# A change to a kernel

A Trainium2 kernel in Tile. Each change is traced through the code before it is run; then its result is given, and at the end why.

## The inputs

From the reference program:

~~~python
D_MODEL = 1024
BATCH = 1
SEQ = 2048
DEPTH = 2
N_A_LAYERS = DEPTH // 2
N_B_LAYERS = DEPTH - N_A_LAYERS
EPS = 1e-6
CHUNK = 128
A_WIDTH = 2 * D_MODEL
A_GROUP_WIDTH = 256
A_GROUPS = A_WIDTH // A_GROUP_WIDTH
HEAD_DIM = 128
DILATED_GROUPS = ((128, 1), (512, 4), (2048, 16))
N_GROUPS = len(DILATED_GROUPS)
Q_HEADS_PER_GROUP = D_MODEL // HEAD_DIM
KV_HEADS_PER_GROUP = 2
Q_PER_KV = Q_HEADS_PER_GROUP // KV_HEADS_PER_GROUP
N_Q_HEADS = N_GROUPS * Q_HEADS_PER_GROUP
N_KV_HEADS = N_GROUPS * KV_HEADS_PER_GROUP
B_WIDTH = Q_HEADS_PER_GROUP * HEAD_DIM
BAND = 128
kernel_name = "yoco_gmlp_dilated_hybrid"
_drawn_inputs = setup_inputs
def setup_inputs(seed: int = 0) -> dict:
    key = jax.random.key(seed)
    ks = jax.random.split(key, 24)
    nrm = lambda k, shape, sc: jax.random.normal(k, shape, jnp.float32) * sc
    D = D_MODEL
    return {
        "x": nrm(ks[0], (BATCH, SEQ, D), 1.0),
        "c": nrm(ks[1], (BATCH, D), 1.0),
        "a_ada_w": nrm(ks[2], (N_A_LAYERS, D, 3 * D), 0.5 * D ** -0.5),
        "a_ada_b": nrm(ks[3], (N_A_LAYERS, 3 * D), 0.01),
        "a_norm_g": 1.0 + nrm(ks[4], (N_A_LAYERS, D), 0.05),
        "a_w_in": nrm(ks[5], (N_A_LAYERS, D, 3 * A_WIDTH), D ** -0.5),
        "a_sgu_g": 1.0 + nrm(ks[6], (N_A_LAYERS, A_WIDTH), 0.05),
        "a_w_spatial": nrm(ks[7], (N_A_LAYERS, A_GROUPS, CHUNK, CHUNK), 0.5 * CHUNK ** -0.5),
        "a_b_spatial": 1.0 + nrm(ks[8], (N_A_LAYERS, A_GROUPS, CHUNK), 0.01),
        "a_w_out": nrm(ks[9], (N_A_LAYERS, A_WIDTH, D), A_WIDTH ** -0.5),
        "kv_ada_w": nrm(ks[10], (D, 2 * D), 0.5 * D ** -0.5),
        "kv_ada_b": nrm(ks[11], (2 * D,), 0.01),
        "kv_norm_g": 1.0 + nrm(ks[12], (D,), 0.05),
        "w_kv": nrm(ks[13], (D, 2 * N_KV_HEADS * HEAD_DIM), D ** -0.5),
        "k_norm_g": 1.0 + nrm(ks[14], (HEAD_DIM,), 0.05),
        "b_ada_w": nrm(ks[15], (N_B_LAYERS, D, 3 * D), 0.5 * D ** -0.5),
        "b_ada_b": nrm(ks[16], (N_B_LAYERS, 3 * D), 0.01),
        "b_norm_g": 1.0 + nrm(ks[17], (N_B_LAYERS, D), 0.05),
        "b_w_in": nrm(ks[18], (N_B_LAYERS, D, N_Q_HEADS * HEAD_DIM + B_WIDTH), D ** -0.5),
        "b_q_norm_g": 1.0 + nrm(ks[19], (N_B_LAYERS, HEAD_DIM), 0.05),
        "b_w_out": nrm(ks[20], (N_B_LAYERS, B_WIDTH, D), B_WIDTH ** -0.5),
    }
def setup_inputs(seed=0):
    import zlib
    import numpy as np
    out = dict(_drawn_inputs(seed))
    spreads = {}
    factors = {'a_ada_b': 8.0,
     'a_norm_g': 5.043,
     'a_sgu_g': 8.0,
     'a_b_spatial': 8.0,
     'kv_ada_b': 8.0,
     'kv_norm_g': 8.0,
     'k_norm_g': 8.0,
     'b_ada_b': 8.0,
     'b_norm_g': 8.0,
     'b_q_norm_g': 8.0}
    for name, (base, spread) in spreads.items():
        noise = np.random.default_rng([zlib.crc32(name.encode()), seed]).standard_normal(out[name].shape)
        drawn = base * np.exp(spread * noise) if base else spread * noise
        out[name] = __import__('jax').numpy.asarray(drawn.astype(out[name].dtype))
    for name, factor in factors.items():
        out[name] = (out[name] * factor).astype(out[name].dtype)
    return out
~~~

## The kernel

This version passes the check below. Parts that the changes do not touch are left out, as marked.

~~~python
from contextlib import ExitStack
import numpy as np
import concourse.bacc as bacc
import concourse.bass as bass
import concourse.tile as tile
from concourse import mybir
from concourse.bass_utils import run_bass_kernel_spmd
from concourse.masks import make_identity
from concourse._compat import with_exitstack
F32 = mybir.dt.float32
F32R = mybir.dt.float32r
AF = mybir.ActivationFunctionType
ALU = mybir.AluOpType
AX = mybir.AxisListType
P = 128
D = 1024
S = 2048
AW = 2048
NQ = 4
TPQ = 4
QT = TPQ * P
NT = S // P
KT = D // P
EPS = 1e-6
NH = 24
DIL = (1, 4, 16)
BIG = 1.0e30
@with_exitstack
def trunk(ctx, tc, out, x, c, a_ada_w, a_ada_b, a_norm_g, a_w_in, a_sgu_g, a_w_spatial,
          a_b_spatial, a_w_out, kv_ada_w, kv_ada_b, kv_norm_g, w_kv, k_norm_g, b_ada_w,
          b_ada_b, b_norm_g, b_w_in, b_q_norm_g, b_w_out, dbg=None):
    nc = tc.nc
    x = x[0]
    out = out[0]
    a_w_in = a_w_in[0]
    a_w_out = a_w_out[0]
    b_w_in = b_w_in[0]
    b_w_out = b_w_out[0]
    cp = ctx.enter_context(tc.tile_pool(name="cp", bufs=1))
    big = ctx.enter_context(tc.tile_pool(name="big", bufs=6))
    wp = ctx.enter_context(tc.tile_pool(name="wp", bufs=9))
# ... lines 42 to 48 stand in the diff
    ps = ctx.enter_context(tc.tile_pool(name="ps", bufs=4, space=bass.MemoryType.PSUM))
    dp = ctx.enter_context(tc.tile_pool(name="dp", bufs=1, space=bass.MemoryType.DRAM))
    x1d = dp.tile([S, D], F32, name="x1d")
    kvd = dp.tile([S, 3, 512], F32, name="kvd")
    qd = [dp.tile([S, D], F32, name=f"qd{g}") for g in range(3)]
    od = [dp.tile([S, D], F32, name=f"od{g}") for g in range(3)]
    std = [dp.tile([S, 16], F32, name=f"std{g}") for g in range(3)]
    zd = dp.tile([S, D], F32, name="zd")
    gd = dp.tile([2, D], F32, name="gd")
    fillers = []
    def fill(n):
        for _ in range(n):
            if not fillers:
                return
            g = fillers.pop(0)
            try:
                next(g)
                fillers.append(g)
            except StopIteration:
                pass
    rate = [0, 0]
    def tick():
        rate[1] += rate[0]
        n = int(rate[1])
        rate[1] -= n
        fill(n)
    def drain():
        while fillers:
            fill(1)
    def evt(name, dt=F32):
        return ep.tile([P, 512], dt, tag="ev", name=name)
    def pst(name, tag="a"):
        return ps.tile([P, 512], F32, tag=tag, name=name)
    ident = cp.tile([P, P], F32, name="ident")
    make_identity(nc, ident)
    ones = cp.tile([P, 1], F32, name="ones")
    nc.vector.memset(ones, 1.0)
    mhalf = cp.tile([P, 16], F32, name="mhalf")
    nc.vector.memset(mhalf, -0.5)
    vec = evt("vec")
# ... lines 89 to 95 stand in the diff
        n = r.shape[0] // P
        nc.sync.dma_start(vec[o:o + n, 0:P], r.rearrange("(k p) -> k p", p=P))
        off.append(o)
        o += n
    pv = pst("pv")
    nc.tensor.transpose(pv[:, 0:P], vec[:, 0:P], ident)
    cols = cp.tile([P, P], F32, name="cols")
# ... lines 103 to 109 stand in the diff
    dist = cp.tile([P, 256], F32, name="dist")
    nc.gpsimd.iota(dist, pattern=[[-1, 256]], base=P, channel_multiplier=1,
                   allow_small_or_imprecise_dtypes=True)
    nc.gpsimd.affine_select(dist, dist, pattern=[[-1, 256]], compare_op=ALU.is_ge,
# ... lines 114 to 159 stand in the diff
        return t
    def rstd_of(ssq, n, width, nm):
        t = sp.tile([P, 16], F32, tag="rs", name=nm)
        nc.gpsimd.tensor_scalar(t[:, 0:n], ssq, 1.0 / width, EPS, ALU.mult, ALU.add)
# ... lines 164 to 182 stand in the diff
        nc.tensor.matmul(pt, lh, u[:, 0, :], start=first, stop=False)
        nc.tensor.matmul(pt, lh, u[:, 1, :], start=False, stop=False)
        nc.tensor.matmul(pt, ll, u[:, 0, :], start=False, stop=last)
    def dense(hs, w, n0, nm, evac):
        pts = {}
        for kh, (hh, hl) in enumerate(hs):
            us = wunits(w, kh * KT, n0, f"{nm}_{kh}_")
            for pr in range(2):
                for t in (2 * pr, 2 * pr + 1):
                    if kh == 0:
                        pts[t] = pst(f"pd_{nm}_{t}", "d")
                for k in range(KT):
                    for t in (2 * pr, 2 * pr + 1):
                        sl = slice(t * P, (t + 1) * P)
                        mm3(pts[t], hh[:, k, sl], hl[:, k, sl], us[k],
                            kh == 0 and k == 0, kh == len(hs) - 1 and k == KT - 1)
                for t in (2 * pr, 2 * pr + 1):
# ... lines 200 to 205 stand in the diff
        sq = sp.tile([P, 16], F32, tag="sq", name=f"sq_{nm}")
        for h in range(n):
            j = evt(f"sqj_{nm}{h}")
            nc.scalar.activation(j, src[:, h * 512:(h + 1) * 512], AF.Square,
                                 accum_out=sq[:, h:h + 1])
        if n > 1:
# ... lines 212 to 219 stand in the diff
                    nc.tensor.transpose(pt[:, kk, i * P:(i + 1) * P],
# ... lines 221 to 227 stand in the diff
                                            ALU.mult, ALU.add)
                nc.scalar.activation(hh[:, k2:k2 + 2, tok], h, AF.Copy)
                nc.gpsimd.tensor_tensor(hl[:, k2:k2 + 2, tok], h,
                                        hh[:, k2:k2 + 2, tok].bitcast(F32), ALU.subtract)
# ... lines 232 to 323 stand in the diff
            nc.sync.dma_start(xt, x[(Q * TPQ + t) * P:(Q * TPQ + t + 1) * P, :])
            xts.append(xt)
        hk = (bigr(f"hkh{Q}"), bigr(f"hkl{Q}"))
        hb = (bigr(f"hbh{Q}"), bigr(f"hbl{Q}"))
        for n in range(2):
            gb = bcast(gd[0:1, n * 512:(n + 1) * 512], f"ga{Q}{n}")
            def ev(t, pt, n=n, gb=gb):
                s_ = slice(n * 512, (n + 1) * 512)
                tmp = evt(f"xo{Q}_{n}_{t}")
                nc.vector.tensor_tensor(tmp, pt, gb, ALU.mult)
                nc.gpsimd.tensor_tensor(xts[t][:, s_], xts[t][:, s_], tmp, ALU.add)
                if n == 1:
                    tt = Q * TPQ + t
                    nc.sync.dma_start(x1d[tt * P:(tt + 1) * P, :], xts[t])
                    normalise(xts[t], f"b{tt}")
                    if t % 2 == 1:
                        norm_T(xts[t - 1:t + 1], t // 2, [hk + affk, hb + affb], f"b{Q}_{t}_")
            dense(yT, a_w_out, n * 512, f"o{Q}{n}", ev)
        return hk, hb
    def head_norm_store(pt, nh, nm):
        w = nh * P
        sq = evt(f"hs_{nm}")
        nc.scalar.activation(sq[:, 0:w], pt[:, 0:w], AF.Square)
        s4 = sp.tile([P, 16], F32, tag="sq", name=f"s4_{nm}")
        nc.vector.tensor_reduce(s4[:, 0:nh], sq[:, 0:w].rearrange("p (h d) -> p h d", d=P),
                                AX.X, ALU.add)
        r = rstd_of(s4[:, 0:nh], nh, P, f"hr_{nm}")
        nc.vector.tensor_tensor(sq[:, 0:w].rearrange("p (h d) -> p h d", d=P),
# ... lines 352 to 358 stand in the diff
            return kvd[rows(t), g0:g0 + n // 2, :].rearrange(
                "p g (h two d) -> p g h two d", h=2, two=2)[:, :, :, part, :]
        def ev0(t, pt):
            kt = head_norm_store(pt, 4, f"k0{Q}_{t}").rearrange("p (g h d) -> p g h d", g=2, h=2)
            for g in range(2):
                nc.sync.dma_start(kvs(t, g, 2, 0)[:, 0], kt[:, g])
        def ev1(t, pt):
            kt = head_norm_store(pt, 2, f"k1{Q}_{t}")
            nc.scalar.activation(kt[:, 256:512], pt[:, 256:512], AF.Copy)
            kt = kt.rearrange("p (g h d) -> p g h d", g=2, h=2)
            nc.sync.dma_start(kvs(t, 2, 2, 0)[:, 0], kt[:, 0])
            nc.sync.dma_start(kvs(t, 0, 2, 1)[:, 0], kt[:, 1])
        def ev2(t, pt):
            vt = evt(f"v2{Q}_{t}")
            nc.scalar.activation(vt, pt, AF.Copy)
            vt = vt.rearrange("p (g h d) -> p g h d", g=2, h=2)
            for g in range(2):
                nc.sync.dma_start(kvs(t, 1 + g, 2, 1)[:, 0], vt[:, g])
        for n, ev in enumerate((ev0, ev1, ev2)):
            dense([hk], w_kv, n * 512, f"kv{Q}{n}", ev)
        for n in (4, 5, 2, 3, 0, 1):
            if Q == NQ - 1 and n == 2:
                fillers.append(attend([(2, b) for b in range(16)]))
                rate[0] = 5.4
            def ev(t, pt, n=n):
                qt = head_norm_store(pt, 4, f"q{n}{Q}_{t}")
# ... lines 385 to 390 stand in the diff
                nc.sync.dma_start(zd[rows(t), n * 512:(n + 1) * 512], zt)
            dense([hb], b_w_in, 3 * D + n * 512, f"z{Q}{n}b", ev)
    stat = [cp.tile([P, 16, 16], F32, name=f"stat{g}") for g in range(3)]
    ecnt = [0]
    def blk_rows(t, g, b):
        if g == 0:
            return t[b * P:(b + 1) * P]
        if g == 1:
            n, r = divmod(b, 4)
            v = t.rearrange("(n i r) w -> n r i w", n=4, r=4) if len(t.shape) == 2 else \
                t.rearrange("(n i r) g w -> n r i g w", n=4, r=4)
            return v[n, r]
        v = t.rearrange("(i r) w -> r i w", r=16) if len(t.shape) == 2 else \
            t.rearrange("(i r) g w -> r i g w", r=16)
        return v[b]
    def evac_copy(dst, src):
        ecnt[0] += 1
        if ecnt[0] % 2:
            nc.vector.tensor_copy(dst, src)
        else:
            nc.scalar.activation(dst, src, AF.Copy)
    def geom(g, b):
        prev = None if g == 2 or (g == 0 and b == 0) or (g == 1 and b < 4) else b - (1, 4)[g]
        nk = 1 if prev is None else 2
        return prev, nk, 4 // nk
    def att_kv(g, b):
        prev, nk, _ = geom(g, b)
        kv = xp.tile([P, 2, 512], F32, tag="xin", name=f"kv{g}_{b}")
        if prev is not None:
            nc.sync.dma_start(kv[:, 0, :], blk_rows(kvd, g, prev)[:, g, :])
        nc.sync.dma_start(kv[:, nk - 1, :], blk_rows(kvd, g, b)[:, g, :])
# ... lines 422 to 426 left out
    def att_1(u):
        g, b, kh = u["id"]
        _, nk, _ = geom(g, b)
        if kh == 0:
            pk = pst(f"pk{g}_{b}").rearrange("p (h b j) -> p h b j", h=2, b=2)
            for h in range(2):
                for j in range(nk):
                    nc.tensor.transpose(pk[:, h, j, :], u["kv"][:, j, h, 0, :], ident)
            kT = ap_.tile([P, 2, 2, P], F32, tag="kT", name=f"kT{g}_{b}")
            evac_copy(kT[:, :, 0:nk, :], pk[:, :, 0:nk, :])
            u["kT"] = kT
        pq = pst(f"pq{g}_{b}_{kh}")
        for h in range(4):
            nc.tensor.transpose(pq[:, h * P:(h + 1) * P], u["qt"][:, h * P:(h + 1) * P], ident)
        qT = ap_.tile([P, 512], F32, tag="qT", name=f"qT{g}_{b}_{kh}")
        nc.scalar.activation(qT, pq, AF.Copy, scale=gqk[:, 0:1])
        u["qT"] = qT
    def att_2(u):
        g, b, kh = u["id"]
        _, nk, hp = geom(g, b)
        w = nk * P
        u["pr"] = []
        for c in range(nk):
            psc = pst(f"ps{g}_{b}_{kh}{c}").rearrange("p (h j) -> p h j", h=hp)
            pr = ap_.tile([P, hp, w], F32, tag="pr", name=f"pr{g}_{b}_{kh}{c}")
            c0 = kh * 4 + c * hp
            mneg = stat[g][:, b, c0:c0 + hp]
            lsum = stat[g][:, b, 8 + c0:8 + c0 + hp]
            for i in range(hp):
                h = c * hp + i
                nc.tensor.matmul(psc[:, i, :], u["qT"][:, h * P:(h + 1) * P],
                                 u["kT"][:, kh, 0:nk, :].rearrange("p b j -> p (b j)"),
                                 start=True, stop=True)
                slope = 2.0 ** (-8.0 * (g * 8 + kh * 4 + h + 1) / NH)
                nc.vector.scalar_tensor_tensor(pr[:, i, :], dist[:, 256 - w:256], slope * DIL[g],
                                               psc[:, i, :], ALU.mult, ALU.subtract)
            nc.vector.tensor_reduce(mneg, pr, AX.X, ALU.min)
            for i in range(hp):
                nc.scalar.activation(pr[:, i, :], pr[:, i, :], AF.Exp, bias=mneg[:, i:i + 1],
                                     scale=-1.0, accum_out=lsum[:, i:i + 1])
            u["pr"].append(pr)
    def att_3(u):
        g, b, kh = u["id"]
        _, nk, hp = geom(g, b)
        u["pT"] = []
        for c in range(nk):
            pp = pst(f"pp{g}_{b}_{kh}{c}").rearrange("p (h j q) -> p h j q", h=hp, j=nk)
            for i in range(hp):
                for j in range(nk):
                    nc.tensor.transpose(pp[:, i, j, :], u["pr"][c][:, i, j * P:(j + 1) * P], ident)
            pT = ap_.tile([P, hp, nk, P], F32, tag="pT", name=f"pT{g}_{b}_{kh}{c}")
            evac_copy(pT, pp)
            u["pT"].append(pT)
    def att_4(u):
        g, b, kh = u["id"]
        _, nk, hp = geom(g, b)
        po = pst(f"po{g}_{b}_{kh}")
        for h in range(4):
            for j in range(nk):
                nc.tensor.matmul(po[:, h * P:(h + 1) * P], u["pT"][h // hp][:, h % hp, j, :],
                                 u["kv"][:, j, kh, 1, :], start=j == 0, stop=j == nk - 1)
        ot = evt(f"ot{g}_{b}_{kh}")
        evac_copy(ot, po)
        nc.sync.dma_start(blk_rows(od[g], g, b)[:, kh * 512:(kh + 1) * 512], ot)
    def attend(blocks):
        us = [{"id": (g, b, kh)} for g, b in blocks for kh in range(2)]
        def load(i):
            if i < len(us):
                g, b, kh = us[i]["id"]
                if kh == 0:
                    us[i]["kv"] = us[i + 1]["kv"] = att_kv(g, b)
                us[i]["qt"] = att_q(g, b, kh)
        load(0)
        for i in range(len(us) + 3):
            for k, st in ((3, att_4), (2, att_3), (1, att_2), (0, att_1)):
                if 0 <= i - k < len(us):
                    if k == 0:
                        load(i + 1)
                        if i % 2:
                            us[i]["kT"] = us[i - 1]["kT"]
                    st(us[i - k])
                    yield
    def local_blocks(Q):
        return [(g, b) for b in range(4 * Q, 4 * Q + 4) for g in (0, 1)]
    def finish():
        wo = []
        for n in range(2):
            wh = big.tile([P, KT, 512], F32R, tag="big", name=f"woh{n}")
            wl = big.tile([P, KT, 512], F32R, tag="big", name=f"wol{n}")
            for kk in range(0, KT, 2):
                raw = rp.tile([P, 2, 512], F32, tag="raw", name=f"rawo{n}{kk}")
                nc.sync.dma_start(raw, b_w_out[kk * P:(kk + 2) * P, n * 512:(n + 1) * 512]
                                  .rearrange("(k p) n -> p k n", p=P))
                nc.scalar.activation(wh[:, kk:kk + 2, :], raw, AF.Copy)
                nc.gpsimd.tensor_tensor(wl[:, kk:kk + 2, :], raw,
                                        wh[:, kk:kk + 2, :].bitcast(F32), ALU.subtract)
            wo.append((wh, wl))
        gb = [bcast(gd[1:2, n * 512:(n + 1) * 512], f"gb{n}") for n in range(2)]
        sw = wp.tile([P, 4, 16, 16], F32, tag="w", name="sw")
        st = [sw[:, g] for g in range(3)]
        mn, den = sw[:, 3, :, 0:8], sw[:, 3, :, 8:16]
        def weights(t0, t1):
            for g in range(3):
# ... lines 530 to 532 left out
                elif g == 1:
# ... lines 534 to 536 left out
                elif t0 == 0:
                    nc.sync.dma_start(std[g].rearrange("(i r) c -> i r c", r=16), stat[g])
            ts_ = slice(t0, t1)
# ... lines 540 to 544 left out
            for g in range(3):
                e = st[g][:, ts_, 0:8]
                nc.vector.tensor_tensor(e, m_, e, ALU.subtract)
                nc.scalar.activation(e, e, AF.Exp)
                l = st[g][:, ts_, 8:16]
                nc.vector.tensor_tensor(l, l, e, ALU.mult)
                if g == 0:
                    nc.vector.tensor_copy(d_, l)
                else:
                    nc.vector.tensor_tensor(d_, d_, l, ALU.add)
            nc.vector.reciprocal(d_, d_)
            for g in range(3):
                e = st[g][:, ts_, 0:8]
                nc.vector.tensor_tensor(e, e, d_, ALU.mult)
        weights(0, NT - TPQ)
        fillers.append(attend(local_blocks(NQ - 1)))
        rate[0] = 3.6
        for t in range(NT):
            if t == NT - TPQ - 2:
                drain()
                weights(NT - TPQ, NT)
            rw = slice(t * P, (t + 1) * P)
            og = [wp.tile([P, D], F32, tag="w", name=f"og{t}_{g}") for g in range(3)]
# ... lines 568 to 570 left out
            for h in range(8):
                hs = slice(h * P, (h + 1) * P)
                nc.scalar.activation(y[:, hs], y[:, hs], AF.Copy, scale=st[0][:, t, h:h + 1])
            for g in (1, 2):
                for h in range(8):
                    hs = slice(h * P, (h + 1) * P)
                    nc.vector.scalar_tensor_tensor(y[:, hs], og[g][:, hs], st[g][:, t, h:h + 1],
                                                   y[:, hs], ALU.mult, ALU.add)
            zt = wp.tile([P, D], F32, tag="w", name=f"zt{t}")
            nc.sync.dma_start(zt, zd[rw, :])
            nc.gpsimd.tensor_tensor(y, y, zt, ALU.mult)
            yb = big.tile([P, 2, KT, P], F32R, tag="big", name=f"yb{t}")
            for q in range(2):
                py = pst(f"pyb{t}_{q}").rearrange("p (k t) -> p k t", k=4)
                for kk in range(4):
                    nc.tensor.transpose(py[:, kk, :], y[:, (q * 4 + kk) * P:(q * 4 + kk + 1) * P], ident)
                ks = slice(q * 4, q * 4 + 4)
                nc.scalar.activation(yb[:, 0, ks, :], py, AF.Copy)
                nc.vector.tensor_tensor(yb[:, 1, ks, :], py, yb[:, 0, ks, :].bitcast(F32), ALU.subtract)
            for n in range(2):
                ns = slice(n * 512, (n + 1) * 512)
                xr = evt(f"xr1{t}_{n}")
                nc.sync.dma_start(xr, x1d[rw, ns])
                pt = pst(f"pf{t}_{n}", "d")
                wh, wl = wo[n]
                for k in range(KT):
                    nc.tensor.matmul(pt, yb[:, 0, k, :], wh[:, k, :], start=k == 0, stop=False)
                    nc.tensor.matmul(pt, yb[:, 0, k, :], wl[:, k, :], start=False, stop=False)
                    nc.tensor.matmul(pt, yb[:, 1, k, :], wh[:, k, :], start=False, stop=k == KT - 1)
                o_ = evt(f"of{t}_{n}")
                nc.vector.tensor_tensor(o_, pt, gb[n], ALU.mult)
                nc.gpsimd.tensor_tensor(o_, o_, xr, ALU.add)
                nc.sync.dma_start(out[rw, ns], o_)
# ... lines 604 to 631 stand in the diff
        "a_b_spatial", "a_w_out", "kv_ada_w", "kv_ada_b", "kv_norm_g", "w_kv", "k_norm_g",
        "b_ada_w", "b_ada_b", "b_norm_g", "b_w_in", "b_q_norm_g", "b_w_out")
_OUTS = (((1, S, D), np.float32),)
def kernel(**inputs):
    arrays = {f"in_{n}_dram": np.asarray(inputs[n]) for n in _INS}
    nc = bacc.Bacc("TRN2", target_bir_lowering=False, num_devices=1)
    ins = [nc.dram_tensor(f"in_{n}_dram", np.asarray(inputs[n]).shape,
                          mybir.dt.from_np(np.asarray(inputs[n]).dtype),
                          kind="ExternalInput").ap() for n in _INS]
    outs = [nc.dram_tensor(f"out_{i}_dram", shape, mybir.dt.from_np(np.dtype(dt)),
                           kind="ExternalOutput").ap() for i, (shape, dt) in enumerate(_OUTS)]
    with tile.TileContext(nc) as tc:
        trunk(tc, outs[0], *ins)
    r = run_bass_kernel_spmd(nc, [arrays], core_ids=[0])
    return r.results[0]["out_0_dram"]
~~~

## The check

Each version is built for the chip and then run in the instruction-level simulator with its race detector on. The run must end, and the outputs must be finite and agree with the reference within bounds. A version can fail by a data race, a semaphore race, a deadlock, NaN or inf, wrong values, a read of memory that it has not written, or a refusal by the build. The simulator fills memory that was never written with NaN and refuses most reads of bytes that still belong to an earlier tile. Tile gives a tile its slot at its first write; tiles of one tag take their slots in the order in which the code first writes them, while other ready work may be reordered; a deadlock over slots is found when the kernel is built.

## Change 1, to the kernel above

~~~diff
--- before.py
+++ after.py
@@ -42,7 +42,6 @@
     rp = ctx.enter_context(tc.tile_pool(name="rp", bufs=2))
     xp = ctx.enter_context(tc.tile_pool(name="xp", bufs=4))
     ep = ctx.enter_context(tc.tile_pool(name="ep", bufs=4))
-    vp = ctx.enter_context(tc.tile_pool(name="vp", bufs=1))
     bp = ctx.enter_context(tc.tile_pool(name="bp", bufs=2))
     sp = ctx.enter_context(tc.tile_pool(name="sp", bufs=4))
     ap_ = ctx.enter_context(tc.tile_pool(name="ap", bufs=2))
@@ -89,7 +88,7 @@
     nc.vector.memset(vec[:, 0:P], 0.0)
     rows = [c[0], a_norm_g[0], kv_norm_g, b_norm_g[0],
             a_ada_b[0, 0:2 * D], kv_ada_b, b_ada_b[0, 0:2 * D],
-            a_b_spatial[0].rearrange("g t -> (g t)"), k_norm_g, b_q_norm_g[0]]
+            a_sgu_g[0], k_norm_g, b_q_norm_g[0]]
     off = []
     o = 0
     for r in rows:
@@ -103,7 +102,10 @@
     nc.vector.tensor_copy(cols, pv[:, 0:P])
     sc = cp.tile([P, KT], F32, name="sc")
     nc.scalar.activation(sc, cols[:, off[0]:off[0] + KT], AF.Silu)
-    b_s = cols[:, off[7]:off[7] + 8]
+    sgu = cols[:, off[7]:off[7] + 16]
+    b_s = cp.tile([P, 8, P], F32, name="b_s")
+    nc.sync.dma_start(b_s, a_b_spatial.rearrange("o g t -> o (g t)").broadcast_to([P, 8 * P])
+                      .rearrange("p (g t) -> p g t", g=8))
     gqk = cp.tile([P, 1], F32, name="gqk")
     nc.vector.tensor_scalar(gqk, cols[:, off[8]:off[8] + 1], cols[:, off[9]:off[9] + 1],
                             float(P) ** -0.5, ALU.mult, ALU.mult)
@@ -114,46 +116,43 @@
                             fill=BIG, base=P, channel_multiplier=1)
     nc.gpsimd.affine_select(dist, dist, pattern=[[1, 256]], compare_op=ALU.is_ge,
                             fill=BIG, base=0, channel_multiplier=-1)
-    def ada_acc(res, w, c0, nm, fast=False):
-        acc = xp.tile([P, D], F32, tag="xin", name=f"acc_{nm}")
+    def ada_acc(res, w, c0, nm):
+        acc = evt(f"acc_{nm}")
         for k in range(KT):
-            if fast:
-                if k % 4 == 0:
-                    wt4 = big.tile([P, 4, D], F32, tag="big", name=f"aw_{nm}{k}")
-                wt = wt4[:, k % 4, :]
+            if k % 2 == 0:
+                wt = xp.tile([P, 2, 512], F32, tag="xin", name=f"aw_{nm}{k}")
+                nc.sync.dma_start(wt, w[k * P:(k + 2) * P, c0:c0 + 512].rearrange("(k p) n -> p k n", p=P))
+            if k == 0:
+                nc.vector.tensor_scalar(acc, wt[:, 0, :], sc[:, 0:1], None, ALU.mult)
             else:
-                wt = xp.tile([P, D], F32, tag="xin", name=f"aw_{nm}{k}")
-            nc.sync.dma_start(wt, w[k * P:(k + 1) * P, c0:c0 + D])
-            if k == 0:
-                nc.vector.tensor_scalar(acc, wt, sc[:, 0:1], None, ALU.mult)
-            else:
-                nc.vector.scalar_tensor_tensor(acc, wt, sc[:, k:k + 1], acc, ALU.mult, ALU.add)
-            yield
+                nc.vector.scalar_tensor_tensor(acc, wt[:, k % 2, :], sc[:, k:k + 1], acc, ALU.mult, ALU.add)
+            if k % 2:
+                yield
         res.append(acc)
-    def ada_col(dst, w, c0, bo, nm, fast=False):
-        res = []
-        yield from ada_acc(res, w, c0, nm, fast)
-        acc = res[0]
-        pc = pst(f"pc_{nm}")
-        for k in range(KT):
-            nc.tensor.matmul(pc[:, k:k + 1], acc[:, k * P:(k + 1) * P], ones, start=True, stop=True)
-        nc.vector.tensor_tensor(dst, pc[:, 0:KT], cols[:, bo:bo + KT], ALU.add)
-    def ada_affine(dst, w, bo, go, nm, fast=False):
-        yield from ada_col(dst[1], w, 0, bo, nm + "sh", fast)
-        yield from ada_col(dst[0], w, D, bo + KT, nm + "sc", fast)
+    def ada_col(dst, w, c0, bo, nm):
+        for h in range(2):
+            res = []
+            yield from ada_acc(res, w, c0 + h * 512, f"{nm}{h}")
+            pc = pst(f"pc_{nm}{h}")
+            for k in range(4):
+                nc.tensor.matmul(pc[:, k:k + 1], res[0][:, k * P:(k + 1) * P], ones, start=True, stop=True)
+            ks = slice(h * 4, h * 4 + 4)
+            nc.vector.tensor_tensor(dst[:, ks], pc[:, 0:4], cols[:, bo + h * 4:bo + h * 4 + 4], ALU.add)
+    def ada_affine(dst, w, bo, go, nm):
+        yield from ada_col(dst[1], w, 0, bo, nm + "sh")
+        yield from ada_col(dst[0], w, D, bo + KT, nm + "sc")
         nc.vector.scalar_tensor_tensor(dst[0], dst[0], 1.0, cols[:, go:go + KT], ALU.add, ALU.mult)
     def ada_gate(w, b, i, nm):
-        res = []
-        yield from ada_acc(res, w, 2 * D, nm)
-        acc = res[0]
-        row = xp.tile([1, D], F32, tag="xin", name=f"gr_{nm}")
-        nc.sync.dma_start(row, b[:, 2 * D:3 * D])
         for h in range(2):
+            res = []
+            cs = slice(h * 512, (h + 1) * 512)
+            yield from ada_acc(res, w, 2 * D + h * 512, f"{nm}{h}")
+            row = evt(f"gr_{nm}{h}")[0:1, :]
+            nc.sync.dma_start(row, b[:, 2 * D + h * 512:2 * D + (h + 1) * 512])
             pg = pst(f"pg_{nm}{h}")
-            nc.tensor.matmul(pg[0:1, :], ones, acc[:, h * 512:(h + 1) * 512], start=True, stop=True)
-            nc.vector.tensor_tensor(row[:, h * 512:(h + 1) * 512], pg[0:1, :],
-                                    row[:, h * 512:(h + 1) * 512], ALU.add)
-        nc.sync.dma_start(gd[i:i + 1, :], row)
+            nc.tensor.matmul(pg[0:1, :], ones, res[0], start=True, stop=True)
+            nc.vector.tensor_tensor(row, pg[0:1, :], row, ALU.add)
+            nc.sync.dma_start(gd[i:i + 1, cs], row)
     def bcast(src, nm):
         t = bp.tile([P, 512], F32, tag="bc", name=nm)
         nc.sync.dma_start(t, src.broadcast_to([P, 512]))
@@ -164,19 +163,21 @@
         nc.gpsimd.tensor_tensor(t[:, 0:n], t[:, 0:n], mhalf[:, 0:n], ALU.pow)
         return t
     wcnt = [0]
-    def wunits(w, k0, n0, nm):
+    def split(hi, lo, src):
+        nc.scalar.activation(hi, src, AF.Copy)
+        i = wcnt[0]
+        wcnt[0] += 1
+        e = nc.gpsimd if i % 4 == 3 else nc.vector
+        e.tensor_tensor(lo, src, hi.bitcast(F32), ALU.subtract)
+    def wunits(w, k0, n0, nm, nk=KT):
         us = []
-        for kk in range(0, KT, 2):
+        for kk in range(0, nk, 2):
             raw = rp.tile([P, 2, 512], F32, tag="raw", name=f"raw_{nm}{kk}")
             nc.sync.dma_start(
                 raw, w[(k0 + kk) * P:(k0 + kk + 2) * P, n0:n0 + 512].rearrange("(k p) n -> p k n", p=P))
             for j in range(2):
                 u = wp.tile([P, 2, 512], F32R, tag="w", name=f"w_{nm}{kk + j}")
-                nc.scalar.activation(u[:, 0, :], raw[:, j, :], AF.Copy)
-                i = wcnt[0]
-                wcnt[0] += 1
-                e = nc.gpsimd if i % 4 == 3 else nc.vector
-                e.tensor_tensor(u[:, 1, :], raw[:, j, :], u[:, 0, :].bitcast(F32), ALU.subtract)
+                split(u[:, 0, :], u[:, 1, :], raw[:, j, :])
                 us.append(u)
         return us
     def mm3(pt, lh, ll, u, first, last):
@@ -200,6 +201,25 @@
                     if kh == len(hs) - 1:
                         evac(t, pts[t])
                     tick()
+    def dense_f(hh, hl, w, n0, nm, evac):
+        pts = [pst(f"pd_{nm}_{i}", "d") for i in range(2)]
+        for kk in range(0, KT, 4):
+            raw = rp.tile([P, 4, 256], F32, tag="raw", name=f"raw_{nm}{kk}")
+            nc.sync.dma_start(
+                raw, w[kk * P:(kk + 4) * P, n0:n0 + 256].rearrange("(k p) n -> p k n", p=P))
+            for j in range(0, 4, 2):
+                u = wp.tile([P, 2, 2, 256], F32R, tag="w", name=f"w_{nm}{kk + j}")
+                split(u[:, 0], u[:, 1], raw[:, j:j + 2, :])
+                for k in (kk + j, kk + j + 1):
+                    for i in range(2):
+                        wh = u[:, 0, k % 2, i * P:(i + 1) * P]
+                        wl = u[:, 1, k % 2, i * P:(i + 1) * P]
+                        nc.tensor.matmul(pts[i], wh, hh[:, k, :], start=k == 0, stop=False)
+                        nc.tensor.matmul(pts[i], wh, hl[:, k, :], start=False, stop=False)
+                        nc.tensor.matmul(pts[i], wl, hh[:, k, :], start=False, stop=k == KT - 1)
+        for i in range(2):
+            evac(i, pts[i])
+            tick()
     def bigr(nm):
         return big.tile([P, KT, QT], F32R, tag="big", name=nm)
     def ssq_of(src, n, nm):
@@ -212,8 +232,9 @@
             nc.vector.tensor_reduce(sq[:, 15:16], sq[:, 0:n], AX.X, ALU.add)
             return sq[:, 15:16]
         return sq[:, 0:1]
-    def norm_T(xts, pr, outs, nm):
-        for k2 in range(0, KT, 2):
+    def norm_T(xts, pr, outs, nm, ks=range(0, KT, 2)):
+        tok = slice(pr * 256, pr * 256 + 256)
+        for k2 in ks:
             pt = pst(f"pt_{nm}{k2}").rearrange("p (k t) -> p k t", k=2)
             for kk in range(2):
                 for i in range(2):
@@ -221,7 +242,6 @@
                                         xts[i][:, (k2 + kk) * P:(k2 + kk + 1) * P], ident)
             for oi, (hh, hl, a, b) in enumerate(outs):
                 h = evt(f"h_{nm}{k2}_{oi}").rearrange("p (k t) -> p k t", k=2)
-                tok = slice(pr * 256, pr * 256 + 256)
                 for kk in range(2):
                     k = k2 + kk
                     nc.vector.tensor_scalar(h[:, kk, :], pt[:, kk, :], a[:, k:k + 1], b[:, k:k + 1],
@@ -232,92 +252,121 @@
     def normalise(xt, nm):
         r = rstd_of(ssq_of(xt, 2, nm), 1, D, f"r_{nm}")
         nc.vector.tensor_scalar(xt, xt, r[:, 0:1], None, ALU.mult)
-    wst = cp.tile([P, 8, 2, P], F32R, name="wst")
+    wst = cp.tile([P, 8, P], F32, name="wst")
     def spatial_weights():
         for g in range(8):
             ws = evt(f"ws{g}")
             nc.sync.dma_start(ws[:, 0:P], a_w_spatial[0, g])
             pw = pst(f"pw{g}")
             nc.tensor.transpose(pw[:, 0:P], ws[:, 0:P], ident)
-            nc.vector.tensor_copy(ws[:, P:2 * P], pw[:, 0:P])
-            nc.gpsimd.affine_select(ws[:, P:2 * P], ws[:, P:2 * P], pattern=[[1, P]],
+            nc.vector.tensor_copy(wst[:, g, :], pw[:, 0:P])
+            nc.gpsimd.affine_select(wst[:, g, :], wst[:, g, :], pattern=[[1, P]],
                                     compare_op=ALU.is_ge, fill=0.0, base=0, channel_multiplier=-1)
-            nc.scalar.activation(wst[:, g, 0, :], ws[:, P:2 * P], AF.Copy)
-            nc.vector.tensor_tensor(wst[:, g, 1, :], ws[:, P:2 * P],
-                                    wst[:, g, 0, :].bitcast(F32), ALU.subtract)
+    def load_x(t):
+        xt = xp.tile([P, D], F32, tag="xin", name=f"x_{t}")
+        nc.sync.dma_start(xt, x[t * P:(t + 1) * P, :])
+        return xt
     def load_hA(Q, aff):
         hA = (bigr(f"hAh{Q}"), bigr(f"hAl{Q}"))
         for pr in range(2):
-            xts = []
+            xts = [load_x(Q * TPQ + pr * 2 + i) for i in range(2)]
             for i in range(2):
-                t = Q * TPQ + pr * 2 + i
-                xt = xp.tile([P, D], F32, tag="xin", name=f"x_{t}")
-                nc.sync.dma_start(xt, x[t * P:(t + 1) * P, :])
-                normalise(xt, f"a{t}")
-                xts.append(xt)
+                normalise(xts[i], f"a{Q * TPQ + pr * 2 + i}")
             norm_T(xts, pr, [hA + aff], f"a{Q}_{pr}_")
         return hA
-    def layer_A(Q, hA, affk, affb):
+    def v_evac(Q, m, sqv, j):
+        def ev(t, pt):
+            mb = m[j // 2][:, t, (j % 2) * 512:(j % 2 + 1) * 512]
+            nc.scalar.activation(mb, pt, AF.Gelu_apprx_tanh)
+            jk = evt(f"jk{Q}_{j}_{t}")
+            nc.scalar.activation(jk, mb, AF.Square, accum_out=sqv[t][:, j:j + 1])
+        return ev
+    def v_tiles(Q):
         m = [big.tile([P, TPQ, D], F32, tag="big", name=f"m{Q}_{h}") for h in range(2)]
-        sqv = [sp.tile([P, 16], F32, tag="sq", name=f"sqv{Q}_{t}") for t in range(TPQ)]
-        def mblk(t, j):
-            return m[j // 2][:, t, (j % 2) * 512:(j % 2 + 1) * 512]
-        for j in range(4):
-            def ev(t, pt, j=j):
-                nc.scalar.activation(mblk(t, j), pt, AF.Gelu_apprx_tanh)
-                jk = evt(f"jk{Q}_{j}_{t}")
-                nc.scalar.activation(jk, mblk(t, j), AF.Square, accum_out=sqv[t][:, j:j + 1])
-            dense([hA], a_w_in, AW + j * 512, f"v{Q}{j}", ev)
-        rv = []
+        return m, [sp.tile([P, 16], F32, tag="sqv", name=f"sqv{Q}_{t}") for t in range(TPQ)]
+    def begin(aff):
+        w = a_ada_w[0]
+        xts = [load_x(t) for t in range(TPQ)]
+        hA = (bigr("hAh0"), bigr("hAl0"))
+        pts = [pst(f"pd_v00_{t}", "d") for t in range(TPQ)]
+        for c in range(4):
+            aw = big.tile([P, KT, 2, 256], F32, tag="big", name=f"aw{c}")
+            for h in range(2):
+                nc.sync.dma_start(aw[:, :, h, :], w[:, h * D + c * 256:h * D + (c + 1) * 256]
+                                  .rearrange("(k p) n -> p k n", p=P))
+            acc = evt(f"acc_a{c}").rearrange("p (h n) -> p h n", h=2)
+            for k in range(KT):
+                if k == 0:
+                    nc.vector.tensor_scalar(acc, aw[:, 0], sc[:, 0:1], None, ALU.mult)
+                else:
+                    nc.vector.scalar_tensor_tensor(acc, aw[:, k], sc[:, k:k + 1], acc, ALU.mult, ALU.add)
+            pc = pst(f"pc_a{c}")
+            for h in range(2):
+                for i in range(2):
+                    nc.tensor.matmul(pc[:, 2 * h + i:2 * h + i + 1], acc[:, h, i * P:(i + 1) * P], ones,
+                                     start=True, stop=True)
+            k2 = slice(2 * c, 2 * c + 2)
+            nc.vector.tensor_tensor(aff[1][:, k2], pc[:, 0:2],
+                                    cols[:, off[4] + 2 * c:off[4] + 2 * c + 2], ALU.add)
+            nc.vector.tensor_tensor(aff[0][:, k2], pc[:, 2:4],
+                                    cols[:, off[4] + KT + 2 * c:off[4] + KT + 2 * c + 2], ALU.add)
+            nc.vector.scalar_tensor_tensor(aff[0][:, k2], aff[0][:, k2], 1.0,
+                                           cols[:, off[1] + 2 * c:off[1] + 2 * c + 2], ALU.add, ALU.mult)
+            us = wunits(a_w_in, 2 * c, AW, f"v00_{c}", 2)
+            if c == 0:
+                for t in range(TPQ):
+                    normalise(xts[t], f"a{t}")
+            for pr in range(2):
+                norm_T(xts[2 * pr:2 * pr + 2], pr, [hA + aff], f"a0_{pr}_", (2 * c,))
+            for k in (2 * c, 2 * c + 1):
+                for t in range(TPQ):
+                    sl = slice(t * P, (t + 1) * P)
+                    mm3(pts[t], hA[0][:, k, sl], hA[1][:, k, sl], us[k - 2 * c], k == 0, k == KT - 1)
+        m, sqv = v_tiles(0)
+        ev = v_evac(0, m, sqv, 0)
+        for t in range(TPQ):
+            ev(t, pts[t])
+        return hA, m, sqv
+    def layer_A(Q, hA, m, sqv, j0):
+        for j in range(j0, 4):
+            dense([hA], a_w_in, AW + j * 512, f"v{Q}{j}", v_evac(Q, m, sqv, j))
         for t in range(TPQ):
             nc.vector.tensor_reduce(sqv[t][:, 15:16], sqv[t][:, 0:4], AX.X, ALU.add)
-            rv.append(rstd_of(sqv[t][:, 15:16], 1, AW, f"rv{Q}_{t}"))
-        for j in range(4):
-            gb = bcast(a_sgu_g[:, j * 512:(j + 1) * 512], f"sg{Q}{j}")
-            def ev(t, pt, j=j, gb=gb):
-                u = evt(f"u{Q}_{j}_{t}")
+            rv = rstd_of(sqv[t][:, 15:16], 1, AW, f"rv{Q}_{t}")
+            for h in range(2):
+                nc.vector.tensor_scalar(m[h][:, t, :], m[h][:, t, :], rv[:, 0:1], None, ALU.mult)
+        mt = [big.tile([P, KT, QT], F32, tag="big", name=f"mt{Q}_{h}") for h in range(2)]
+        def mix(e):
+            pm = pst(f"pm{Q}_{e}")
+            for t in range(TPQ):
+                nc.tensor.matmul(pm[:, t * P:(t + 1) * P], m[e // 8][:, t, (e % 8) * P:(e % 8 + 1) * P],
+                                 wst[:, e // 2, :], start=True, stop=True)
+            nc.vector.scalar_tensor_tensor(
+                mt[e // 8][:, e % 8, :].rearrange("p (c t) -> p c t", t=P),
+                pm.rearrange("p (c t) -> p c t", t=P), sgu[:, e:e + 1],
+                b_s[:, e // 2, :].unsqueeze(1).broadcast_to([P, TPQ, P]), ALU.mult, ALU.add)
+        for j in range(8):
+            def ev(i, pt, j=j):
+                e = 2 * j + i
+                mix(e)
+                u = evt(f"u{Q}_{e}")
                 nc.scalar.activation(u, pt, AF.Gelu_apprx_tanh)
-                vb = mblk(t, j)
-                vs = vp.tile([P, 2, 512], F32R, tag="vs", name=f"vs{Q}_{j}_{t}")
-                nc.scalar.activation(vs[:, 0, :], vb, AF.Copy, scale=rv[t][:, 0:1])
-                nc.vector.scalar_tensor_tensor(vs[:, 1, :], vb, rv[t][:, 0:1],
-                                               vs[:, 0, :].bitcast(F32), ALU.mult, ALU.subtract)
-                pm = pst(f"pm{Q}_{j}_{t}")
-                for gg in range(2):
-                    g = 2 * j + gg
-                    s_ = slice(gg * 256, gg * 256 + 256)
-                    nc.tensor.matmul(pm[:, s_], wst[:, g, 0, :], vs[:, 0, s_], start=True, stop=False)
-                    nc.tensor.matmul(pm[:, s_], wst[:, g, 0, :], vs[:, 1, s_], start=False, stop=False)
-                    nc.tensor.matmul(pm[:, s_], wst[:, g, 1, :], vs[:, 0, s_], start=False, stop=True)
-                nc.vector.tensor_tensor(vb, pm, gb, ALU.mult)
-                for gg in range(2):
-                    g = 2 * j + gg
-                    s_ = slice(gg * 256, gg * 256 + 256)
-                    nc.vector.scalar_tensor_tensor(vb[:, s_], vb[:, s_], b_s[:, g:g + 1], u[:, s_],
-                                                   ALU.add, ALU.mult)
-            dense([hA], a_w_in, j * 512, f"u{Q}{j}", ev)
-        yT = [(bigr(f"y0h{Q}"), bigr(f"y0l{Q}")), None]
-        for j in range(4):
-            def ev(t, pt, j=j):
-                z = evt(f"z{Q}_{j}_{t}")
+                nc.vector.tensor_tensor(mt[e // 8][:, e % 8, :], mt[e // 8][:, e % 8, :], u, ALU.mult)
+            dense_f(*hA, a_w_in, j * 256, f"u{Q}{j}", ev)
+        yT = []
+        for j in range(8):
+            if j % 4 == 0:
+                yT.append((bigr(f"yh{Q}{j}"), bigr(f"yl{Q}{j}")))
+            def ev(i, pt, j=j):
+                e = 2 * j + i
+                z = evt(f"z{Q}_{e}")
                 nc.scalar.activation(z, pt, AF.Silu)
-                nc.gpsimd.tensor_tensor(mblk(t, j), mblk(t, j), z, ALU.mult)
-            dense([hA], a_w_in, 2 * AW + j * 512, f"z{Q}{j}", ev)
-        def ytrans(j):
-            for t in range(TPQ):
-                py = pst(f"py{Q}_{j}_{t}").rearrange("p (k t) -> p k t", k=4)
-                for kk in range(4):
-                    nc.tensor.transpose(py[:, kk, :], mblk(t, j)[:, kk * P:(kk + 1) * P], ident)
-                hh, hl = yT[j // 2]
-                ks = slice((j % 2) * 4, (j % 2) * 4 + 4)
-                tk = slice(t * P, (t + 1) * P)
-                nc.scalar.activation(hh[:, ks, tk], py, AF.Copy)
-                nc.vector.tensor_tensor(hl[:, ks, tk], py, hh[:, ks, tk].bitcast(F32), ALU.subtract)
-        ytrans(0)
-        ytrans(1)
-        yT[1] = (bigr(f"y1h{Q}"), bigr(f"y1l{Q}"))
-        ytrans(2)
-        ytrans(3)
+                y = mt[e // 8][:, e % 8, :]
+                nc.vector.tensor_tensor(y, y, z, ALU.mult)
+                yh, yl = yT[e // 8]
+                nc.scalar.activation(yh[:, e % 8, :], y, AF.Copy)
+                nc.gpsimd.tensor_tensor(yl[:, e % 8, :], y, yh[:, e % 8, :].bitcast(F32), ALU.subtract)
+            dense_f(*hA, a_w_in, 2 * AW + j * 256, f"z{Q}{j}", ev)
         xts = []
         for t in range(TPQ):
             xt = xp.tile([P, D], F32, tag="xin", name=f"xr{Q}_{t}")
@@ -352,7 +401,7 @@
                                 pt[:, 0:w].rearrange("p (h d) -> p h d", d=P),
                                 r[:, 0:nh].unsqueeze(2).broadcast_to([P, nh, P]), ALU.mult)
         return sq
-    def proj_B(Q, hk, hb):
+    def proj_B(Q, hk, hb, ahead):
         def rows(t):
             return slice((Q * TPQ + t) * P, (Q * TPQ + t + 1) * P)
         def kvs(t, g0, n, part):
@@ -385,6 +434,8 @@
                 nc.sync.dma_start(qd[n // 2][rows(t), (n % 2) * 512:(n % 2 + 1) * 512], qt)
             dense([hb], b_w_in, n * 512, f"q{Q}{n}", ev)
         for n in range(2):
+            if n == 1:
+                ahead()
             def ev(t, pt, n=n):
                 zt = evt(f"zb{n}{Q}_{t}")
                 nc.scalar.activation(zt, pt, AF.Silu)
@@ -604,28 +655,29 @@
                 tick()
     affa, affk, affb = (tuple(cp.tile([P, KT], F32, name=f"aff{n}{i}") for i in range(2))
                         for n in "akb")
-    fillers.append(ada_affine(affa, a_ada_w[0], off[4], off[1], "a", fast=True))
-    drain()
-    spatial_weights()
     def rest_of_ada():
         yield from ada_gate(a_ada_w[0], a_ada_b, 0, "ga")
         yield from ada_affine(affk, kv_ada_w, off[5], off[2], "k")
         yield from ada_affine(affb, b_ada_w[0], off[6], off[3], "b")
         yield from ada_gate(b_ada_w[0], b_ada_b, 1, "gb")
+    hA, m, sqv = begin(affa)
+    fillers.append(rest_of_ada())
+    rate[0] = 1.5
+    spatial_weights()
     for Q in range(NQ):
-        hA = load_hA(Q, affa)
-        if Q == 0:
-            fillers.append(rest_of_ada())
-            rate[0] = 1
-        elif Q == NQ - 1:
+        if Q > 0:
             fillers.append(attend(local_blocks(Q - 1)))
             rate[0] = 1.4
-        hk, hb = layer_A(Q, hA, affk, affb)
+        hk, hb = layer_A(Q, hA, m, sqv, 1 if Q == 0 else 0)
         drain()
-        if 0 < Q < NQ - 1:
-            fillers.append(attend(local_blocks(Q - 1)))
-            rate[0] = 1.5
-        proj_B(Q, hk, hb)
+        nxt = {}
+        def ahead(Q=Q):
+            if Q + 1 < NQ:
+                nxt["hA"] = load_hA(Q + 1, affa)
+        proj_B(Q, hk, hb, ahead)
+        if Q + 1 < NQ:
+            hA = nxt["hA"]
+            m, sqv = v_tiles(Q + 1)
     drain()
     finish()
 _INS = ("x", "c", "a_ada_w", "a_ada_b", "a_norm_g", "a_w_in", "a_sgu_g", "a_w_spatial",
~~~

### Trace

1. Diff in order.
 - Pool `vp` is removed.
 - `rows` takes `a_sgu_g[0]` in place of the spatial bias. `sgu` is new, and `b_s` becomes a DMA-loaded [P,8,P] tile.
 - `ada_acc`, `ada_col` and `ada_gate` work in 512-column halves, with accumulators in tag `ev` and weights in `xin`.
 - `split`, `wunits(nk)` and `dense_f` are new.
 - `norm_T` gets `ks`; `wst` becomes plain F32.
 - `begin`, `v_evac` and `v_tiles` are new, with tag `sqv`.
 - `layer_A` produces feature-major `mt` and `yT`.
 - `proj_B` calls `ahead` at n == 1. The driver changes rates and fillers.

2. Rows of `vec`: c and three norms fill 0..31, three ada biases of 16 each fill 32..79, `a_sgu_g` fills 80..95, and the two head norms sit at 96 and 97. That gives off[4]=32, off[7]=80, off[8]=96, off[9]=97, within 128 rows. `sgu[:, e]` holds g[e*128+p]. `b_s` is written whole by one DMA whose source has partition step 0, and a source may repeat.

3. Space: `vp` gives back 4 KiB, `wst` shrinks from 8 to 4 KiB, `b_s` adds 4 KiB, and `sqv` adds four small tiles. The aw tile is 8*2*256*4 = 16 KiB, the size of `big`; raw [P,4,256] is 4 KiB as before. The sum does not grow materially.

4. `begin`, c=0: `aw[:, :, 0, :]` holds shift columns 0..255, and h=1 holds scale columns 1024..1279. acc is [P,2,256]. pc columns 0,1 go to `aff[1]`, and 2,3 to `aff[0]`. Biases are off[4] and off[4]+8, which matches `ada_affine`. At c=3, k2 = 6..7. Several `start=True` matmuls in one bank clear bits, not data, and each column is a single matmul, so they keep their values. `norm_T(..., (2*c,))` reads exactly columns 2c and 2c+1 of aff, just written. hA k-slices are written for both pr before `mm3`. The four pts occupy the four "d" banks, each one group opened at k == 0 and closed at k == 7.

5. Slots in `begin`: first writes in `big` run aw0, hAh0, hAl0, aw1, aw2, aw3, which is six. m0 then takes aw0's slot. `xin` holds four x tiles for all of `begin`, and nothing else uses that tag there. `ev` holds acc briefly, then h tiles, with four slots. No shortage.

6. Are the filler results traced before their readers? `rest_of_ada` has 8+16+16+8 = 48 yields, so 49 calls exhaust it. Ticks in Q=0 before `bcast(gd[0:1...])`: v for j=1..3 gives 12, and sixteen `dense_f` calls give 32, so 44. At 1.5 that is 66 calls. gd, affk and affb are all written before being read.

7. Does `attend` still hold `xin` when `layer_A` asks for four xr tiles? It has 16 units of 4 stages, 64 yields, 65 calls. Ticks for Q>0: 16+32 = 48; at rate 1.4 that is 67 calls. It ends before xr loads, so that suspicion fails. Its blocks belong to quarter Q-1, whose kvd and qd rows were written in `proj_B(Q-1)`; predecessors lie in the same or an earlier quarter.

8. `ada_acc`: for k even, wt loads rows k and k+1; at k=7, `wt[:, 1, :]` is used, then the yield. `ada_col` h=1 writes dst[:,4:8] with biases bo+4..bo+7. `ada_gate`: pg[0:1,:] = ones.T @ acc, then row half h goes to its own half of gd. row is written by DMA before being read. A live acc takes one of four `ev` slots across yields; the evacuations use short-lived tiles, so progress remains.

9. `dense_f`: wh = u[:,0,k%2,i*P..], and since kk+j is even, k%2 picks raw row j or j+1. lhsT is [K, 128 features], rhs is [K, 512 tokens], output one bank. Three products per k; start only at k=0's first, stop at k=7's last. Both operands are F32R, and each has been written as F32R by `split` or `norm_T`. Gpsimd operands in `split` are raw and u, both SBUF.

10. `mix(e)`: pm[d, t] = sum over s of m[s,d] * wst[s,t]. wst is W transposed, masked to t-s >= 0. Both operands are F32. Group e//2 matches width 256. The result is pm*sgu + b_s, with b along tokens, broadcast over four chunks; the old form was (pm*g + b)*u. Here u multiplies afterwards, and z later. m was scaled in place by rv, whose sums cover columns 0..3 of `sqv`, all written (j=0 in `begin` for Q=0). Only one PSUM tensor input appears.

11. `big` slots in `layer_A`. u phase: hA 2, m 2, mt 2 = 6. z phase j=0: m is dead, so yh0 and yl0 fit: 6. At j=4: hA 2, mt[1], yh0, yl0 make 5; mt[0] is dead after yl's e=7, so yh4 fits as the sixth. yl4 is a seventh. Does it lock? It can only take a slot when an hA tile is released, after the j=7 matmuls.

12. What do j=5..7 need? PSUM "d" banks are freed by the Silu read; z tiles are freed by the vector multiply into y; raw and w tiles by splits and matmuls; mt[1] slices are disjoint. None reads yl4. The next first write in tag `big` is hkh, far later. So the yl writes can stand aside while other ready work runs, including the splits put on gpsimd. After j=7, hA is released, yl4 gets a slot, and its reader `dense(yT)` follows. No cycle, given that the blocked first write here holds back only its own tag and what depends on it.

13. Out projection, n=1: yT[0] is finished after kh=0, so live are yT[1] 2 plus hk and hb 4 = 6. It fits, since hA and mt are gone. Feature tile kh*8+k equals e, matching `yh[:, e % 8, :]`.

14. `ahead` at n == 1: hk is dead after the kv projections, hb 2, the new hA 2. x tiles in `xin` come two at a time with fillers empty for Q<3; at Q=3 nothing is loaded. `v_tiles(Q+1)` in `sqv` follows the reads of the former four. Step 1's removed `vp` has no remaining user in the printed code.

15. Forecast: index maps, filler counts, bank groups and operand types close. The riskiest new access is the first write `yl[e % 8, :]` at j=4, a seventh `big` tile. It is closed by `dense_f(*hA, ..., 2 * AW + j * 256, ...)`, whose remaining work does not depend on it. A scheduler that stalled the whole gpsimd stream there would give a build deadlock; that remains the main doubt. The version is expected to pass.

Verdict before the run: it passes the check (chance of passing: 77 in 100).

### Result

The version passed the check.

## Why change 1 passed

A near version deadlocked:

~~~text
DeadlockException: Deadlock detected!
Tile xr0_3_2494 (needed by I-2495, InstDMACopy from kernel.py::371) is waiting for a slot of tag 'xin' of pool 'xp' (bufs=4); all of that tag's slots are held by acc_gb_2394, xr0_0_2488, xr0_1_2490, xr0_2_2492.
Tile ga11_8106 (needed by I-8107, InstDMACopy from kernel.py::156) is waiting for a slot of tag 'bc' of pool 'bp' (bufs=2); all of that tag's slots are held by ga01_2795, ga10_7832.
Tile raw_kv01_0_4_3421 (needed by I-3422, InstDMACopy from kernel.py::174) is waiting for a slot of tag 'raw' of pool 'rp' (bufs=2); all of that tag's slots are held by raw_kv01_0_0_3405, raw_kv01_0_2_3413.
[cut]
~~~

From that version to this one:

~~~diff
--- before.py
+++ after.py
@@ -118,22 +118,25 @@
                             fill=BIG, base=0, channel_multiplier=-1)
     def ada_acc(res, w, c0, nm):
-        acc = xp.tile([P, D], F32, tag="xin", name=f"acc_{nm}")
+        acc = evt(f"acc_{nm}")
         for k in range(KT):
-            wt = xp.tile([P, D], F32, tag="xin", name=f"aw_{nm}{k}")
-            nc.sync.dma_start(wt, w[k * P:(k + 1) * P, c0:c0 + D])
+            if k % 2 == 0:
+                wt = xp.tile([P, 2, 512], F32, tag="xin", name=f"aw_{nm}{k}")
+                nc.sync.dma_start(wt, w[k * P:(k + 2) * P, c0:c0 + 512].rearrange("(k p) n -> p k n", p=P))
             if k == 0:
-                nc.vector.tensor_scalar(acc, wt, sc[:, 0:1], None, ALU.mult)
+                nc.vector.tensor_scalar(acc, wt[:, 0, :], sc[:, 0:1], None, ALU.mult)
             else:
-                nc.vector.scalar_tensor_tensor(acc, wt, sc[:, k:k + 1], acc, ALU.mult, ALU.add)
-            yield
+                nc.vector.scalar_tensor_tensor(acc, wt[:, k % 2, :], sc[:, k:k + 1], acc, ALU.mult, ALU.add)
+            if k % 2:
+                yield
         res.append(acc)
     def ada_col(dst, w, c0, bo, nm):
-        res = []
-        yield from ada_acc(res, w, c0, nm)
-        acc = res[0]
-        pc = pst(f"pc_{nm}")
-        for k in range(KT):
-            nc.tensor.matmul(pc[:, k:k + 1], acc[:, k * P:(k + 1) * P], ones, start=True, stop=True)
-        nc.vector.tensor_tensor(dst, pc[:, 0:KT], cols[:, bo:bo + KT], ALU.add)
+        for h in range(2):
+            res = []
+            yield from ada_acc(res, w, c0 + h * 512, f"{nm}{h}")
+            pc = pst(f"pc_{nm}{h}")
+            for k in range(4):
+                nc.tensor.matmul(pc[:, k:k + 1], res[0][:, k * P:(k + 1) * P], ones, start=True, stop=True)
+            ks = slice(h * 4, h * 4 + 4)
+            nc.vector.tensor_tensor(dst[:, ks], pc[:, 0:4], cols[:, bo + h * 4:bo + h * 4 + 4], ALU.add)
     def ada_affine(dst, w, bo, go, nm):
         yield from ada_col(dst[1], w, 0, bo, nm + "sh")
@@ -141,15 +144,14 @@
         nc.vector.scalar_tensor_tensor(dst[0], dst[0], 1.0, cols[:, go:go + KT], ALU.add, ALU.mult)
     def ada_gate(w, b, i, nm):
-        res = []
-        yield from ada_acc(res, w, 2 * D, nm)
-        acc = res[0]
-        row = xp.tile([1, D], F32, tag="xin", name=f"gr_{nm}")
-        nc.sync.dma_start(row, b[:, 2 * D:3 * D])
         for h in range(2):
+            res = []
+            cs = slice(h * 512, (h + 1) * 512)
+            yield from ada_acc(res, w, 2 * D + h * 512, f"{nm}{h}")
+            row = evt(f"gr_{nm}{h}")[0:1, :]
+            nc.sync.dma_start(row, b[:, 2 * D + h * 512:2 * D + (h + 1) * 512])
             pg = pst(f"pg_{nm}{h}")
-            nc.tensor.matmul(pg[0:1, :], ones, acc[:, h * 512:(h + 1) * 512], start=True, stop=True)
-            nc.vector.tensor_tensor(row[:, h * 512:(h + 1) * 512], pg[0:1, :],
-                                    row[:, h * 512:(h + 1) * 512], ALU.add)
-        nc.sync.dma_start(gd[i:i + 1, :], row)
+            nc.tensor.matmul(pg[0:1, :], ones, res[0], start=True, stop=True)
+            nc.vector.tensor_tensor(row, pg[0:1, :], row, ALU.add)
+            nc.sync.dma_start(gd[i:i + 1, cs], row)
     def bcast(src, nm):
         t = bp.tile([P, 512], F32, tag="bc", name=nm)
@@ -661,5 +663,5 @@
     hA, m, sqv = begin(affa)
     fillers.append(rest_of_ada())
-    rate[0] = 1
+    rate[0] = 1.5
     spatial_weights()
     for Q in range(NQ):
~~~

The place most easily broken is the overlap of `rest_of_ada` with the four `xr` loads of Q=0. `xin` has four slots, and all four `xr` tiles stay live until the n == 1 evacuations.

The near version shows this: `xr0_3` waits while `acc_gb`, `xr0_0`, `xr0_1` and `xr0_2` hold the tag. There the generator needs 49 calls (48 yields). Before the `xr` loads come 12 + 32 = 44 ticks, and `rate[0] = 1` gives 44 calls. `acc_gb` has then done k=0..3. Its k=4 weight tile comes after `xr0_3` in the order of first writes and needs `xin` too, so `acc_gb` cannot be released. The rule, from the check's text, is first writes in code order within a tag. The `bc` and `raw` waits are likely downstream.

Two changes break the cycle:
- `rate[0] = 1.5` gives 66 calls, so the generator ends at tick 33, in the z phase, before any `xr` load.
- `acc = evt(f"acc_{nm}")` and `row = evt(...)` take the accumulator and the gate row out of `xin`. Only the short-lived `wt` stays there.

Halving the width while yielding only `if k % 2` keeps the total at 48 yields. Which of the two changes would suffice alone is not run.

On a chip. No chip run of this version is shown, and a pass in the simulator leaves that open.

The trace in hindsight. The forecast was right. Steps 6 to 8 decide it, but in pieces. Step 6 counts 49 calls against 66, yet only to show that `gd`, `affk` and `affb` are written before they are read. Step 7 asks the `xin` question only for `attend`, where 67 calls cover 65. Step 8 puts the accumulators in `ev`. No step joins these into the Q=0 question that the near version failed.

Step 12, which step 15 ranks riskiest, assumed that a blocked first write of the seventh `big` tile holds back only its own tag. The pass settles that this build finds an order for it. Step 14 rests on printed lines for `vp`, which the build bears out.

To carry over. When background work that holds a tile across yields shares a tag with foreground tiles that fill all its slots, count its calls (yields plus one) against ticks times rate up to the first foreground load, and check which tag its long-lived tiles use.
